# A change to a kernel

A Trainium2 kernel in Tile. Each change is traced through the code before it is run; then its result is given, and at the end why.

## The inputs

From the reference program:

~~~python
D_MODEL = 1024
BATCH = 1
SEQ = 1024
DEPTH = 1
GRID_W = 64
CTX_LEN = 256
HEAD_DIM = 64
A_HEADS = 8
A_KV_HEADS = 2
A_GROUPS = A_HEADS // A_KV_HEADS
B_HEADS = 8
B_KV_HEADS = 2
B_GROUPS = B_HEADS // B_KV_HEADS
WINDOW = 128
BLOCK = 128
ROPE_THETA = 10000.0
D_FF = 2816
CONV_WIDTH = 3
LN_EPS = 1e-5
QK_EPS = 1e-6
N_MOD = 6
DEEPNORM_ALPHA = (2.0 * DEPTH) ** 0.25
DEEPNORM_BETA = (8.0 * DEPTH) ** -0.25
OFF_QA = 0
OFF_KA = OFF_QA + A_HEADS * HEAD_DIM
OFF_VA = OFF_KA + A_KV_HEADS * HEAD_DIM
OFF_QB = OFF_VA + A_KV_HEADS * HEAD_DIM
OFF_KB = OFF_QB + B_HEADS * HEAD_DIM
OFF_VB = OFF_KB + B_KV_HEADS * HEAD_DIM
OFF_GA = OFF_VB + B_KV_HEADS * HEAD_DIM
OFF_GB = OFF_GA + D_MODEL
IN_COLS = OFF_GB + D_MODEL
kernel_name = "hybrid_window_axial_gqa_convffn_dit_layer"
_drawn_inputs = setup_inputs
def setup_inputs(seed: int = 0) -> dict:
    key = jax.random.key(seed)
    ks = jax.random.split(key, 24)
    f32 = jnp.float32
    def normal(k, shape, scale):
        return jax.random.normal(k, shape, f32) * scale
    L = DEPTH
    return {
        "x": normal(ks[0], (BATCH, SEQ, D_MODEL), 1.0),
        "c": normal(ks[1], (BATCH, D_MODEL), 1.0),
        "ctx": normal(ks[2], (BATCH, CTX_LEN, D_MODEL), 1.0),
        "c_ctx": normal(ks[3], (D_MODEL,), 1.0),
        "w_mod": normal(ks[4], (L, D_MODEL, N_MOD * D_MODEL), 0.5 * D_MODEL ** -0.5),
        "b_mod": normal(ks[5], (L, N_MOD * D_MODEL), 0.02),
        "w_in": normal(ks[6], (L, D_MODEL, IN_COLS), D_MODEL ** -0.5),
        "b_in": normal(ks[7], (L, IN_COLS), 0.02),
        "attn_sink": normal(ks[8], (L, A_HEADS), 0.5),
        "q_norm_g": 1.0 + normal(ks[9], (L, HEAD_DIM), 0.05),
        "k_norm_g": 1.0 + normal(ks[10], (L, HEAD_DIM), 0.05),
        "w_branch_a": normal(ks[11], (L, A_HEADS * HEAD_DIM, D_MODEL), (A_HEADS * HEAD_DIM) ** -0.5),
        "w_branch_b": normal(ks[12], (L, B_HEADS * HEAD_DIM, D_MODEL), (B_HEADS * HEAD_DIM) ** -0.5),
        "w_out": normal(ks[13], (L, D_MODEL, D_MODEL), DEEPNORM_BETA * D_MODEL ** -0.5),
        "ln1_g": 1.0 + normal(ks[14], (L, D_MODEL), 0.05),
        "ln1_b": normal(ks[15], (L, D_MODEL), 0.02),
        "w_up": normal(ks[16], (L, D_MODEL, 2 * D_FF), D_MODEL ** -0.5),
        "conv_w": normal(ks[17], (L, CONV_WIDTH, 2 * D_FF), CONV_WIDTH ** -0.5),
        "conv_b": normal(ks[18], (L, 2 * D_FF), 0.02),
        "w_down": normal(ks[19], (L, D_FF, D_MODEL), DEEPNORM_BETA * D_FF ** -0.5),
        "ln2_g": 1.0 + normal(ks[20], (L, D_MODEL), 0.05),
        "ln2_b": normal(ks[21], (L, D_MODEL), 0.02),
    }
def setup_inputs(seed=0):
    import zlib
    import numpy as np
    out = dict(_drawn_inputs(seed))
    spreads = {}
    factors = {'ctx': 8.0,
     'c_ctx': 4.175,
     'b_mod': 6.204,
     'b_in': 8.0,
     'attn_sink': 8.0,
     'q_norm_g': 8.0,
     'k_norm_g': 8.0,
     'w_branch_a': 3.036,
     'ln1_b': 2.857,
     'conv_b': 8.0,
     'ln2_b': 2.756}
    for name, (base, spread) in spreads.items():
        noise = np.random.default_rng([zlib.crc32(name.encode()), seed]).standard_normal(out[name].shape)
        drawn = base * np.exp(spread * noise) if base else spread * noise
        out[name] = jnp.asarray(drawn.astype(out[name].dtype))
    for name, factor in factors.items():
        out[name] = (out[name] * factor).astype(out[name].dtype)
    return out
~~~

## The kernel

This version passes the check below. Parts that the changes do not touch are left out, as marked.

~~~python
from contextlib import ExitStack
import concourse.bass as bass
import concourse.tile as tile
from concourse import mybir
from concourse._compat import with_exitstack
F32 = mybir.dt.float32
R32 = mybir.dt.float32r
AF = mybir.ActivationFunctionType
ALU = mybir.AluOpType
AX = mybir.AxisListType
P = 128
D = 1024
T = 1024
NC = 256
# ... lines 15 to 17 left out
NK = T + NC
# ... lines 19 to 39 left out
LN2_S = slice(0, 512), slice(512, 768), slice(768, 1024)
# ... lines 41 to 58 left out
LN1_S = slice(0, 512), slice(512, 768), slice(768, 1024)
# ... lines 60 to 70 left out
):
# ... lines 72 to 94 left out
    sinkb = ctile([P, 8], F32, "sinkb")
# ... lines 96 to 136 left out
    def wsplit(wr, nm, le="vector"):
# ... lines 138 to 148 left out
    def spread_load(src, n, engs):
        rows[n] = ht(f"row{n}")
        hput(f"row{n}")
# ... lines 152 to 160 left out
    def mod(w, row, bias, o):
        nc.vector.tensor_tensor_reduce(out=w, in0=w, in1=row, scale=1.0, scalar=bias, op0=ALU.mult, op1=ALU.add,
# ... lines 163 to 189 left out
    def modulate(k):
# ... lines 191 to 206 left out
        if k == 0:
# ... lines 208 to 211 left out
            high(slice(0, HALF))
            high(slice(HALF, T))
            product(0, 1)
            low(slice(0, HALF))
            product(1, 1)
            low(slice(HALF, T))
            w0.append(wsplit(wr1[1], "qb1"))
        else:
            high(slice(0, T))
# ... lines 221 to 223 left out
            low(slice(0, T))
# ... lines 225 to 237 left out
    for _ in range(NWARM):
# ... lines 239 to 243 left out
    for k in range(KT):
# ... lines 245 to 254 left out
        for a in (0, 4):
            ts = [slice(t * P, (t + 1) * P) for t in range(a, a + 4)]
# ... lines 257 to 265 left out
    def constants():
# ... lines 267 to 273 left out
        nc.sync.dma_start(sinkb, sink.partition_broadcast(P))
        nc.sync.dma_start(ln1c, ln1)
        nc.sync.dma_start(ln2c, ln2)
    def prepare():
# ... lines 278 to 280 left out
        nc.vector.tensor_scalar(out=negsink, in0=sinkb, scalar1=-1.0, scalar2=None, op0=ALU.mult)
    def bc(ap, H):
        return ap.unsqueeze(1).to_broadcast([P, H, HD])
    def rope(eng, dst, src, H, cs, sn, nm, t1=None, t2=None):
# ... lines 285 to 304 left out
    def rms_scale(x3, H, nm, sq, ss=None, late=False):
# ... lines 306 to 357 left out
    def kv_alloc():
        KL.extend(ht(f"KL{h}", dt=R32) for h in range(4))
        KC.append(ht("KC", (P, 4, NC), R32))
# ... lines 361 to 385 left out
            k3 = kv[:, 0:256].rearrange("p (h d) -> p h d", d=HD)
            split(k3, ks[:, :, 0:HD], ks[:, :, HD:P], nc.vector, nc.vector)
        def s3():
            ks = st["ks"]
            tr = acc_tile(f"ktr{t}", R32).rearrange("p (h q) -> p h q", h=4)
            for h in range(4):
                nc.tensor.transpose(tr[:, h], ks[:, h], identr)
            if t < NT:
                for h in range(4):
                    (nc.vector.tensor_copy if t == NT - 1 else nc.scalar.copy)(KL[h][:, t * P:(t + 1) * P], tr[:, h])
            else:
                nc.scalar.copy(KC[0][:, :, (t - NT) * P:(t - NT + 1) * P], tr)
        return [s1] + [lambda: None] * GAP + [s2, s3]
    class Unit:
        def __init__(self, br, i, g):
            self.br, self.i, self.g = br, i, g
            self.id = f"{br}_{i}_{g}"
            if br == 1:
                self.k0, self.w, self.nc_ = 0, T, 2
                self.kt = list(range(10))
            else:
                w = [j for j in (i - 1, i, i + 1) if 0 <= j < NT]
                self.k0, self.w, self.nc_ = w[0] * P, len(w) * P, 1
                self.kt = w + [8, 9]
            self.pc = {}
        def qprep(self, mk=None):
            nm = self.id
            q3 = qtile(self.br, self.i)[:, self.g * 256:(self.g + 1) * 256].rearrange("p (h d) -> p h d", d=HD)
            qs = qp.tile([P, 4, P], R32, tag="qs", name=f"qs{nm}", bufs=1)
            split(q3, qs[:, :, 0:HD], qs[:, :, HD:P], nc.gpsimd, nc.gpsimd)
            tr = (mk or pt_tile)(f"qtr{nm}", R32)
            for h in range(4):
                nc.tensor.transpose(tr[:, h * P:(h + 1) * P], qs[:, h], identr)
            q1 = qp.tile([P, 512], R32, tag="q1", name=f"q1{nm}", bufs=2)
            q2 = qp.tile([P, 512], R32, tag="q2", name=f"q2{nm}", bufs=2)
            nc.scalar.copy(q1, tr)
            nc.sync.dma_start(q2[0:HD].bitcast(F32), q1[HD:P].bitcast(F32))
            nc.sync.dma_start(q2[HD:P].bitcast(F32), q1[0:HD].bitcast(F32))
            self.q = q1, q2
        def qk(self, o, h, ks, stop=True):
            hs = slice(h * P, (h + 1) * P)
            nc.tensor.matmul(o, self.q[0][:, hs], ks, start=True, stop=False)
            nc.tensor.matmul(o, self.q[1][:, hs], ks, start=False, stop=stop)
        def begin(self):
            self.nm = small(f"nm_{self.id}", (P, 4))
            self.sm = small(f"sm_{self.id}", (P, 4))
            self.other = negsink[:, self.g * 4:self.g * 4 + 4]
        def qscale(self, t):
            return t[:, self.i, self.g * 4:self.g * 4 + 4]
        def lat(self, h):
            kh = self.br * 2 + self.g
            s = None if self.w == 256 and h in S1 else s_tile(f"s{self.id}_{h}")
            if s is None:
                s = pt_tile(f"s{self.id}_{h}")
                self.qk(s[:, 0:256], h, KL[kh][:, self.k0:self.k0 + 256], False)
                if self.i == 0:
                    nc.tensor.matmul(s[:, 128:256], identr, maskr[:, 1], start=False, stop=True)
                else:
                    nc.tensor.matmul(s[:, 0:128], identr, maskr[:, 0], start=False, stop=True)
                self.qk(s[:, 256:512], h, KC[0][:, kh])
                o = s
            elif self.br == 1:
                for c in (0, 512):
                    self.qk(s[:, c:c + 512], h, KL[kh][:, c:c + 512])
                o = s
            else:
                w = self.w
                l = s[:, 512 - w:512]
                self.qk(l, h, KL[kh][:, self.k0:self.k0 + w], False)
                if w == 384:
                    nc.tensor.matmul(l.rearrange("p (a b) -> p a b", b=P)[:, 0::2, :], identr, maskr,
                                     start=False, stop=True)
                elif self.i == 0:
                    nc.tensor.matmul(l[:, 128:256], identr, maskr[:, 1], start=False, stop=True)
                else:
                    nc.tensor.matmul(l[:, 0:128], identr, maskr[:, 0], start=False, stop=True)
                self.qk(s[:, 512:512 + NC], h, KC[0][:, kh])
                o = s[:, 512 - w:512 + NC]
            hs = slice(h, h + 1)
            if self.br:
# ... lines 466 to 474 stand in the diff
            self.pc[h] = row
        def cxp(self, h0):
            kh = self.br * 2 + self.g
            s = pt_tile(f"sx{self.id}_{h0}")
            for n, h in enumerate((h0, h0 + 1)):
                self.qk(s[:, n * NC:(n + 1) * NC], h, KC[0][:, kh])
            for n, h in enumerate((h0, h0 + 1)):
                hs = slice(h, h + 1)
                self.pc[h] = p = p_tile(f"p{self.id}_{h}")
# ... lines 484 to 494 stand in the diff
            nc.tensor.transpose(tr[0:4, 0:P], self.sm, ident)
            self.rb = att.tile([P, 2, P], F32, tag="rb", name=f"rb{self.id}", bufs=2)
            row = self.rb[0:4, 0]
            if self.br:
                nc.vector.reciprocal(row, tr[0:4, 0:P])
            else:
                nc.scalar.copy(row, tr[0:4, 0:P])
            dn = dpool.tile([4, P], F32, tag=f"dn{self.id}", name=f"dn{self.id}")
            tokens.append(f"dn{self.id}")
            nc.sync.dma_start(dn, row)
            for a in range(2):
                nc.sync.dma_start(self.rb[a * HD:(a + 1) * HD],
                                  dn.rearrange("(b a) q -> a b q", a=2)[a].partition_broadcast(HD))
        def score_steps(self):
            steps = [lambda h=h: self.lat(h) for h in range(4)]
            if not self.br:
                return steps + [self.norm]
            steps.insert(2, lambda: self.cxp(2))
            return steps
        def context(self):
            self.begin()
            if self.br:
                self.other = small(f"nmc_{self.id}", (P, 4))
                self.cxp(0)
        def pslice(self, h, n):
            return self.pc[h][:, n * P:(n + 1) * P]
        def value_steps(self):
            nm, kt = self.id, self.kt
            vh = self.br * 2 + self.g
            last = self.id == f"1_{NT - 1}_1"
            parts = {}
            def tr_step(n):
                tr = pt_tile(f"ptr{nm}_{n}")
                for h in range(4):
                    nc.tensor.transpose(tr[:, h * P:(h + 1) * P], self.pslice(h, n), ident)
                hi = att.tile([P, 512], R32, tag="pth", name=f"pth{nm}_{n}", bufs=4)
                lo = att.tile([P, 512], R32, tag="ptl", name=f"ptl{nm}_{n}", bufs=4)
                pooled = n in POOL_LO[self.br] and not last
                if pooled:
                    rw = side_tile()
                    nc.scalar.copy(rw, tr)
                    split(rw, hi, lo, nc.gpsimd, nc.gpsimd)
                else:
                    nc.scalar.copy(hi, tr)
                    nc.vector.tensor_tensor(out=lo, in0=tr, in1=hi.bitcast(F32), op=ALU.subtract)
                parts[n] = hi, lo
                return pooled
            def av_step(n):
                first = self.left == len(kt)
                self.left -= 1
                if first:
                    self.av = ps2.tile([P, 512], F32, tag="av", name=f"av{nm}")
                hi, lo = parts.pop(n)
                v = VT[kt[n] // 2][:, kt[n] % 2, vh]
                nc.tensor.matmul(self.av, v, hi, start=first, stop=False)
                nc.tensor.matmul(self.av, v, lo, start=False, stop=self.left == 0)
            def out_step():
                av = self.av
                avs = side_tile()
                nc.scalar.copy(avs, av)
                up = att.tile([HD, 512], F32, tag="up", name=f"up{nm}", bufs=1)
                nc.gpsimd.tensor_scalar(out=up, in0=avs[HD:P], scalar1=1.0, scalar2=0.0, op0=ALU.mult, op1=ALU.add)
                ot = att.tile([P, 2, P], F32, tag="ot", name=f"ot{nm}", bufs=1)
                oe = nc.gpsimd if self.br and not last else nc.vector
                for h in range(2):
                    oe.tensor_tensor(out=ot[h * HD:(h + 1) * HD],
                                     in0=avs[0:HD].rearrange("p (a b q) -> p a b q", b=2, q=P)[:, :, h],
                                     in1=up.rearrange("p (a b q) -> p a b q", b=2, q=P)[:, :, h], op=ALU.add)
                nc.gpsimd.tensor_tensor(out=ot, in0=ot, in1=self.rb, op=ALU.mult)
                hf = self.i // 4
                qs = slice((self.i % 4) * P, (self.i % 4 + 1) * P)
                split(ot, otile(self.br, hf, 0, self.g)[:, :, qs], otile(self.br, hf, 1, self.g)[:, :, qs],
                      nc.gpsimd, nc.gpsimd)
            def step(ns):
                pooled = [tr_step(n) for n in ns]
                for n, pl in zip(ns, pooled):
                    clk[0] += 1
                    avq.append((self, n, clk[0] + LAG[self.br] + (PLAG[self.br] if pl else 0)))
                    av_issue()
            self.left = len(kt)
# ... lines 575 to 605 left out
    def fetch_raw():
        while raws[0] < len(rawq) and raws[0] - raws[1] < RAWB:
# ... lines 608 to 617 left out
            if NT in tiles:
                cx = ph1.tile([P, NC], F32, tag="cx", name=f"cx{k}", bufs=2)
                nc.sync.dma_start(cx, ctxT[k])
            rawt[key] = wr, cx
    def prefetch(gi, k):
# ... lines 623 to 631 left out
        nm, src, tiles = groups[gi]
# ... lines 633 to 637 left out
        if cx is not None:
            nc.scalar.activation(cx, cx, AF.Identity, bias=modx[:, k:k + 1], scale=modx[:, 8 + k:9 + k])
            c = [ph1.tile([P, NC], R32, tag="ch", name=f"c{a}{k}", bufs=4) for a in "hl"]
# ... lines 641 to 655 left out
    def mods(us):
        span[0] += us
        while done[0] < min(int(total * span[0] / span[1] + 0.01), total):
            col, row, o = late[done[0]]
            fetch()
            mod(fetched[done[0]], row, bmc[:, col:col + 1], o)
# ... lines 662 to 667 left out
    def gate(f, hf):
        ps = acc_tile(f"g{f}_{hf}")
        s = slice(hf * HALF, (hf + 1) * HALF)
        for k in range(KT):
            h, l = ready["g", f][k // 4]
            n = slice(k % 4 * P, (k % 4 + 1) * P)
# ... lines 674 to 704 left out
    rawq += [(gi, k, a) for gi, k in order for a in ((0, 1) if gi == "g" else (0,))]
    fetch_raw()
    for _ in range(WRING // 2):
        fetch()
    constants()
    bias_qa = bias_tile(b_qa, "bias_qa")
    ahead = [2 if gi in (0, 2, 3) else 4 for gi, _ in order]
    span[1] = sum(6 * KT if gi == "g" else 1.5 * len(groups[gi][2])
                  for gi, _ in order[:order.index((0, KT - 1)) + 1])
    nxt = 0
    for n, (gi, k) in enumerate(order):
        if (gi, k) == (0, 0):
            loads.close()
            bias_kv = bias_tile(b_kv, "bias_kv")
        if gi != "g":
            fetch_raw()
        while nxt < len(order) and sum(ahead[n:nxt + 1]) <= 8:
            prefetch(*order[nxt])
            nxt += 1
        if gi == "g":
            for hf in (0, 1):
                last = gate(k, hf)
                mods(3 * KT)
                if not turn[0]:
                    prepare()
                    nc.vector.tensor_scalar(out=bias_qa, in0=bias_qa, scalar1=0.125, scalar2=None, op0=ALU.mult)
                side_step()
                if hf == 0:
                    fetch_raw()
            continue
        nm, src, tiles = groups[gi]
        if k == 0:
            acc = {t: acc_tile(f"acc{nm}{t}") for t in tiles}
            slow[0] = gi > 1
        w, c = ready.pop((gi, k))
        for t in tiles:
            if t < NT:
                s = slice(t * P, (t + 1) * P)
                a = hT[k][0][:, s], hT[k][1][:, s]
            else:
                s = slice((t - NT) * P, (t - NT + 1) * P)
                a = c[0][:, s], c[1][:, s]
            mm3(acc[t], a, w, k == 0, k == KT - 1)
        mods(1.5 * len(tiles))
        if k == KT - 1:
            for t in sorted(tiles, key=lambda t: (t < NT, t)):
                if gi < 2:
                    kv = ph1.tile([P, 512], F32, tag="kv", name=f"kv{t}", bufs=KVB)
                    nc.vector.tensor_tensor(out=kv, in0=acc[t], in1=bias_kv, op=ALU.add)
                    queue.append(kv_post(t, kv))
                else:
                    q_evac(0, t, acc[t], bias_qa)
                    queue.append(qpost(0, t))
            if gi == 0:
                queue += [[lambda u=u: units[u].qprep(acc_tile)] for u in (0, 1)]
        elif not slow[0] or k % 2:
            side_step()
    while queue or flight:
        side_step()
    hput("ropet")
    zero = ph1.tile([P, 4], F32, tag="zero", name="zero")
    nc.vector.tensor_scalar(out=zero, in0=last[:, 0:4], scalar1=-(2.0 ** 100), scalar2=None, op0=ALU.min)
    nc.scalar.activation(zero, zero, AF.Exp)
    nc.gpsimd.tensor_tensor(out=sinkb[:, 0:4], in0=sinkb[:, 0:4], in1=zero, op=ALU.add)
    hTp.release()
    ph1.release()
    ps1.release()
    opool = tc.alloc_tile_pool(name="opool", bufs=1, side="left", reuse_waits="tile")
    O = {}
    def otile(br, hf, hl, g):
        key = br, hf, hl, g
        if key not in O:
            O[key] = opool.tile([P, 2, HALF], R32, tag="O", name="O%d%d%d%d" % key, bufs=12)
        return O[key]
    att = tc.alloc_tile_pool(name="att", bufs=1, side="right", reuse_waits="tile")
    ps2 = tc.alloc_tile_pool(name="ps2", bufs=1, space=PSUM, reuse_waits="tile")
    def pt_tile(name, dt=F32):
        return ps2.tile([P, 512], dt, tag="pt", name=name, bufs=3)
    def s_tile(name):
        return ps2.tile([P, T], F32, tag="s", name=name, bufs=2)
# ... lines 785 to 791 stand in the diff
        turn[0] ^= 1
        return side[:, turn[0]]
    def small(name, shape):
        return att.tile(list(shape), F32, tag=name.split("_")[0], name=name,
                        bufs=4)
    avq = []
    clk = [0]
    def av_issue(flush=False):
        while avq:
            u = avq[0][0]
            c = [e for e in avq if e[0] is u and (flush or e[2] <= clk[0])]
            if not c:
                return
            e = min(c, key=lambda e: e[2])
            avq.remove(e)
            u.av_step(e[1])
            if u.left == 0:
                u.out_step()
    bT = {}
    def branch_steps(br, wsrc, halves, wpool, engs, f2s=range(4)):
        steps = []
        w = {}
        def ld(f, key):
            l = wpool.tile([P, 4, P], R32, tag="wlo", name=f"lwb{br}_{key}", bufs=1)
            r = wpool.tile([P, 4, P], F32, tag="wraw", name=f"rwb{br}_{key}", bufs=1)
            nc.sync.dma_start(r, wsrc[f // 2][:, (f % 2) * 4:(f % 2) * 4 + 4])
            h = wpool.tile([P, 4, P], R32, tag="whl", name=f"hwb{br}_{key}", bufs=2)
            split(r, h, l, *engs)
            w[f] = h, l
        def grp(f, hf, mk):
            if (br, f) not in bT:
                bT[br, f] = ht(f"bT{br}_{f}")
            b = bT[br, f][:, hf * HALF:(hf + 1) * HALF]
            nc.sync.dma_start(b, sgd[br * KT + f][:, hf * HALF:(hf + 1) * HALF])
            wh, wl = w[f]
            ps = mk(f"b{br}_{f}_{hf}")
            for j in range(4):
                a = O[br, hf, 0, j // 2][:, j % 2], O[br, hf, 1, j // 2][:, j % 2]
                mm3(ps, (wh[:, j], wl[:, j]), a, j == 0, j == 3)
            nc.vector.tensor_tensor(out=b, in0=ps, in1=b, op=ALU.mult)
        fs = [f for f2 in f2s for f in (2 * f2, 2 * f2 + 1)]
        steps.append(lambda: [ld(f, f"{f}_{halves[0]}") for f in fs[:2]])
        for n, f in enumerate(fs):
            for hf in halves:
                mk = s_half if br and f % 2 and hf else pt_tile
                steps.append(lambda f=f, hf=hf, mk=mk: grp(f, hf, mk))
            if n + 2 < len(fs):
                steps.append(lambda f=fs[n + 2]: ld(f, f"{f}_{halves[0]}"))
        return steps
    def done(br, i, g):
        if g and i % 2:
            hput(f"Q{br}_{i - 1}")
        if g and i == NT - 1:
            hput(f"KL{br * 2}", f"KL{br * 2 + 1}")
    fill = []
    nu = len(units)
    vq = []
    for u in range(nu + 1):
        vs, fs = [], []
        while vq and (vq[0] <= u - VL or vq[0] >= 16 or u >= 17):
            vs += units[vq.pop(0)].value_steps()
        ss = []
        if u < nu:
            ss = units[u].score_steps()
            if u + 2 < nu:
                ss.append(units[u + 2].qprep)
        if u == 31:
            first = branch_steps(1, w_b, (0, 1), att, (nc.gpsimd, nc.gpsimd), (0,))
            first[0]()
        for hf, (u0, u1) in enumerate(FILL):
            if u == u0:
                fill += branch_steps(0, w_a, (hf,), att, (nc.gpsimd, nc.gpsimd))
                ends = [n * (u1 - u0) / len(fill) for n in range(len(fill))]
            if u0 <= u < u1:
                fs = [fill.pop(0) for e in ends if u - u0 <= e < u - u0 + 1]
        if u < nu:
            ss = [units[u].context] + ss
        seq = []
        for lst, of, sp in ((ss, 0.0, SPAN[u >= 17]), (vs, VOFF, VSPAN), (fs, 0.0, 1.0)):
            for n, st_ in enumerate(lst):
                seq.append((of + sp * (n + 0.5) / len(lst), st_))
        for _, st_ in sorted(seq, key=lambda e: e[0]):
# ... lines 874 to 883 left out
    def weight(src, nm, n=8, tag="w", he=None, le=None, rtag="raw"):
# ... lines 885 to 904 left out
    att.release()
# ... lines 906 to 916 left out
    def hsl(hf):
        return slice(hf * HALF, (hf + 1) * HALF)
# ... lines 919 to 938 left out
    def merge(f, parts=(slice(0, T),)):
# ... lines 940 to 949 left out
    for f in range(2, KT):
# ... lines 951 to 964 left out
        merge(f, [slice(hs[0] * HALF, (hs[-1] + 1) * HALF) for hs in halves])
# ... lines 966 to 1013 left out
    def ln_steps(zs, zq, s, nm, emit, first, gap, gap1, gap2, each, pm=2, order=range(KT)):
# ... lines 1015 to 1018 left out
        def stats():
# ... lines 1020 to 1023 left out
            for t in range(n):
                ts = slice(s.start + t * P, s.start + (t + 1) * P)
# ... lines 1026 to 1068 left out
    def emit1(f, s):
        hf = s.start // HALF
        w = s.stop - s.start
        c = slice(s.start - hf * HALF, s.stop - hf * HALF)
# ... lines 1073 to 1130 left out
    def wring(src, nm, n=8, le=None, which=None):
# ... lines 1132 to 1171 left out
    def dsrc(p, k):
        w = w_dn[k], w_dn[NH + k]
        lo, hi = slice(0, 4), slice(4, 8)
# ... lines 1175 to 1182 left out
        pool, tag, bufs = (post, "raw", 3) if n < 3 else (*xs[n - 3], 1)
# ... lines 1184 to 1228 left out
    def up_mm(j, gv, slices):
        ps, w, done = up_start(j, gv)
        for s in slices:
# ... lines 1232 to 1235 left out
            c = slice(s.start - hf * HALF, s.stop - hf * HALF)
# ... lines 1237 to 1314 left out
        (a11, a12), (_, a22) = [[r[:, 4 * n:4 * n + 4].rearrange("p a b -> p (a b)") for n in (0, 1)]
                                for r in wraw[j]]
# ... lines 1317 to 1333 left out
    def prod(j, n, o, start, stop):
        w = wtile.pop((j, n))
        for k in range(4):
            c = slice(k * P, (k + 1) * P)
            mm3(o, (w[:, 0, c], w[:, 1, c]), opnd(prods[n], k), start and k == 0, stop and k == 3, not start)
            tick(HALF / 0.8)
    def add(o, p, q, e=nc.vector):
        e.tensor_tensor(out=o, in0=p, in1=q, op=ALU.add)
    lohalf, hihalf = slice(0, HALF), slice(HALF, T)
# ... lines 1343 to 1412 left out
    d3, evict, after = [], [], []
    h0, h1 = hsl(0), hsl(1)
    def product(p):
# ... lines 1416 to 1418 left out
        for k in range(NH):
# ... lines 1420 to 1428 left out
            for f in range(4):
                c = slice(f * P, (f + 1) * P)
# ... lines 1431 to 1509 left out
    def tok(f):
# ... lines 1511 to 1513 left out
        for t in range(nt):
            ts = slice(t * P, (t + 1) * P)
            nc.tensor.matmul(st[:, t:t + 1], z[:, ts], onec, start=False, stop=True, skip_group_check=True)
        for t in range(nt):
            ts = slice(t * P, (t + 1) * P)
# ... lines 1519 to 1523 left out
        for t in range(nt):
            ts = slice(t * P, (t + 1) * P)
            nc.tensor.matmul(st[:, nt + t:nt + t + 1], pr[2 + f // 4][:, f % 4, ts], onec, start=False, stop=True,
                             skip_group_check=True)
    def last_mm(o, f, r, ks):
        q = slice(r.start - HALF, r.stop - HALF)
        c = slice(f * P, (f + 1) * P)
# ... lines 1531 to 1569 left out
    for t, a in OTO:
# ... lines 1571 to 1577 left out
        ts = slice(s.start + t * P, s.start + (t + 1) * P)
# ... lines 1579 to 1587 left out
def _arrange(i):
# ... lines 1589 to 1606 left out
    def pair(w):
# ... lines 1608 to 1623 left out
    a = dict(
        xT=A(x.T).reshape(KT, P, T),
        ctxT=A(ctx.T).reshape(KT, P, NC),
# ... lines 1627 to 1641 left out
        w_a=A(pair(np.asarray(i["w_branch_a"])[0])),
        w_b=A(pair(np.asarray(i["w_branch_b"])[0])),
# ... lines 1644 to 1680 left out
~~~

## The check

Each version is built for the chip and then run in the instruction-level simulator with its race detector on. The run must end, and the outputs must be finite and agree with the reference within bounds. A version can fail by a data race, a semaphore race, a deadlock, NaN or inf, wrong values, a read of memory that it has not written, or a refusal by the build. The simulator fills memory that was never written with NaN and refuses most reads of bytes that still belong to an earlier tile. Tile gives a tile its slot at its first write; tiles of one tag take their slots in the order in which the code first writes them, while other ready work may be reordered; a deadlock over slots is found when the kernel is built.

## Change 1, to the kernel above

~~~diff
--- before.py
+++ after.py
@@ -466,9 +466,12 @@
                 p = self.pc[h]
                 row, out = p, p[:, 0:T]
             else:
+                n = self.w + NC
                 if h % 2 == 0:
                     self.pair = p_tile(f"p{self.id}_{h}").rearrange("p (a b) -> p a b", a=2)
-                out = row = self.pair[:, h % 2, 0:self.w + NC]
+                    nc.gpsimd.tensor_scalar(out=self.pair[:, :, n], in0=sinkb[:, self.g * 4 + h:self.g * 4 + h + 2], scalar1=-1.0,
+                                            scalar2=0.0, op0=ALU.mult, op1=ALU.add)
+                row, out = (self.pair[:, h % 2, 0:m] for m in (n + 1, n))
             nc.vector.tensor_scalar(out=out, in0=o, scalar1=self.qscale(nqs)[:, hs] if self.br else -1.0,
                                     scalar2=self.other[:, hs], op0=ALU.mult, op1=ALU.min, accum_out=self.nm[:, hs])
             nc.scalar.activation(row, row, AF.Exp, bias=self.nm[:, hs], scale=-1.0, accum_out=self.sm[:, hs])
@@ -484,11 +487,6 @@
                 nc.vector.tensor_scalar(out=p[:, T:NK], in0=s[:, n * NC:(n + 1) * NC], scalar1=self.qscale(nqs)[:, hs],
                                         scalar2=FBIG, op0=ALU.mult, op1=ALU.min, accum_out=self.other[:, hs])
         def norm(self):
-            hc = slice(self.g * 4, self.g * 4 + 4)
-            f = small(f"f_{self.id}", (P, 4))
-            nc.vector.tensor_tensor(out=f, in0=self.nm, in1=sinkb[:, hc], op=ALU.add)
-            nc.scalar.activation(f, f, AF.Exp)
-            nc.vector.tensor_tensor(out=self.sm, in0=self.sm, in1=f, op=ALU.add)
             nc.vector.reciprocal(self.sm, self.sm)
         def rows(self):
             tr = pt_tile(f"str{self.id}")
@@ -785,7 +783,7 @@
     def s_half(name):
         return s_tile(name)[:, 0:HALF]
     def p_tile(name):
-        return att.tile([P, NK], F32, tag="p", name=name, bufs=8)
+        return att.tile([P, NK + 2], F32, tag="p", name=name, bufs=8)
     side = ht("side", (P, 2, 512))
     turn = [0]
     def side_tile():
~~~

### Trace

1. The diff, hunk by hunk.
 - In `lat`, branch 0: `n = self.w + NC`. For even `h`, a new GpSimd `tensor_scalar` writes `self.pair[:, :, n]` from two columns of `sinkb`. `row` becomes `n + 1` wide and `out` stays `n` wide.
 - In `norm`: the tile `f`, its add, its `Exp` and the add into `self.sm` go; the reciprocal stays.
 - In `p_tile`: tag "p", 8 slots, width `NK` to `NK + 2`, that is 1280 to 1282 fp32.

2. Shapes in branch 0. 1282 splits as `(a b)` with a=2 into b=641. A middle unit (`i` = 3) has `w` = 384, so n = 640, the last legal index. The edge units (`i` = 0 and 7) have `w` = 256, so n = 512. The GpSimd output is [P, 2] with step 641 elements and the input is `sinkb[:, g*4+h : g*4+h+2]`, also [P, 2]. For g=1, h=2 that is columns 6 and 7 of 8. Both operands lie in SBUF, which GpSimd may use, and the 4-byte offsets suit fp32. In bounds.

3. Is the sink term right in branch 0? The `Exp` computes exp(-1.0·row + nm), and column n holds -sink, giving exp(sink + nm). The removed lines formed `self.nm + sinkb`, took `Exp`, and added it to `sm`. `accum_out=self.sm[:, hs]` now includes that element through the accumulator. The row maximum still comes from `out`, n wide, together with `self.other`, the slice of `negsink`. Same sum.

4. Who writes each column before `Exp` in branch 0? Columns 0..n-1 come from VectorE through `out`; column n comes from GpSimd, at h=0 for rows 0 and 1 and at h=2 for rows 2 and 3. Rows h=1 and h=3 reuse the same `self.pair`. These are tracked tile accesses, so ScalarE's read depends on both writers. In `sinkb`, the load is the DMA in `constants`, and the later GpSimd add into `sinkb[:, 0:4]` precedes the units in the code. Closed for branch 0.

5. Readers after `Exp`: `pslice` takes `n * P:(n + 1) * P`. With `w` = 384 there are five key tiles, ending at column 640; with `w` = 256 there are four, ending at 512. The extra exponential is not transposed. `norm` still reads `self.sm`, whose four columns the four `Exp` instructions wrote. Removing `f` leaves no printed reader of it.

6. `p_tile` is shared, so what does its new width do in branch 1? `cxp` stores `self.pc[h] = p = p_tile(...)`, unsliced, and writes `p[:, T:NK]`, columns 1024 to 1279. In `lat`, the branch-1 lines are `p = self.pc[h]` and `row, out = p, p[:, 0:T]`. VectorE writes columns 0 to 1023. Then `nc.scalar.activation(row, row, AF.Exp, ...)` reads `row`, which is the whole tile: columns 0 to 1281.

7. Does anything write columns 1280 and 1281 of a branch-1 tile? The new GpSimd write stands in the `else` arm, under `if h % 2 == 0`, on `self.pair` only. `cxp` stops at `NK` and `out` stops at `T`. `p_tile` returns a bare tile with no fill. Nothing printed writes them. At h=0 of the first branch-1 unit, ScalarE therefore reads two fp32 per partition that this tile never received. Before the change `row` was exactly `NK` wide and the two writes covered it.

8. What lies there? The tag has 8 slots. If branch-0 pairs used the slot before, bytes 5120 to 5127 belong to such a pair, where column 1281 may hold an exponential; the simulator refuses such a read. If the slot is fresh, those bytes still belong to an earlier tile of a released pool, or were never written and hold NaN. Either is a read of memory without a value of this tile. Without a refusal, the values would enter `self.sm` through `accum_out`, since the sum covers all of `row`.

9. Remaining place: space. Eight slots grow by 8 bytes each before padding, a small growth; the pool total cannot be formed from the printed lines. No PSUM tile or hand-written semaphore changes.

10. Weighing. The branch-0 sink folding closes on shapes, values and writers. The branch-1 `Exp` over the widened tile is met on every schedule, since no ordering supplies a writer for columns 1280 and 1281. A space refusal is only a remote possibility. The forecast is a refused read of unwritten or stale bytes, with NaN or wrong sums only as consequences.

Verdict before the run: it reads memory that it has not written, or goes out of bounds (chance of passing: 3 in 100).

### Result

The version read memory that it had not written, or went out of bounds.

~~~text
RuntimeError: Attempt to read data for sbuf tensor p1_0_0_0_4960 (id: 806) accessed memory that's potentially conflicting with
  - p0_6_0_0_4478 (line 786, id: 729)
~~~

## Trying a fix

Steps 6 to 8 found it. `p1_0_0_0` is branch 1's first tile; `p0_6_0_0`, allocated at line 786, held those bytes, with columns 640 and 1281 as its sinks. Branch 1's `row` must end at `NK`; the wider tile stays for the pairs.

~~~diff
--- before.py
+++ after.py
@@ -465,5 +465,5 @@
             if self.br:
                 p = self.pc[h]
-                row, out = p, p[:, 0:T]
+                row, out = p[:, 0:NK], p[:, 0:T]
             else:
                 n = self.w + NC
~~~

`row` again covers exactly columns 0 to 1279, which `cxp` and `lat` write, so the `Exp` and its sum match the version before. `self.pc[h]` becomes a slice, as branch 0 already stores, and `pslice` stays below `NK`. No count or space changes, and the build already accepted the wider tile. The remaining risk is a fault in later units or in branch 0's values that the stop hid; the sink algebra makes it small. Chance of passing: 94 in 100.

The patched version passed the check.

The run confirms that ending `row` at `NK` cures the fault; the patched version was not run on a chip. Nothing of the change is given up, and no order is added. Cutting the tile to `[:, 0:NK]` where `cxp` allocates it would serve as well. That `p1_0_0_0` is "branch 1's first tile" is likely, not shown, since the unit list is left out.

## Why change 1 failed

In most reads, ScalarE's `Exp` here included, an instruction may read only columns of a tile that were written under that tile's own name; the rule is the check's, and the message reports its breach. Before the change the two writes filled the whole tile, so passing it unsliced was safe. Without the refusal, `accum_out=self.sm[:, hs]` would add the exponentials of two foreign values to the softmax denominator. Whether they could move the outputs past the bounds was not run.

The trace in hindsight. Steps 6 and 7 decided it, and they hold. The message settles step 8's alternatives in favour of a slot used before, by a branch-0 pair. Step 9 left the pool total unformed because its lines are left out; the build went through, so space was no obstacle. The patched version keeps the branch-0 sink column, so steps 2 to 5 stand under this check.

To carry over. When a shared tile helper is widened for one caller, check every other caller that passes its tile unsliced to an instruction, and compare the columns read with the columns written there.
